# A change to a kernel

A Trainium2 kernel in raw Bass. Each change is traced through the code before it is run; then its result is given, and at the end why.

## The inputs

From the reference program:

~~~python
D_MODEL = 1024
BATCH = 1
SEQ = 512
DEPTH = 1
CHUNK = 64
POOL_GROUPS = 4
POOL_WINDOWS = (2, 4, 8, 16)
POOL_WIDTH = D_MODEL // 2
POOL_GROUP_DIM = POOL_WIDTH // POOL_GROUPS
SB_HEAD_DIM = 64
SB_HEADS = D_MODEL // 128
SB_WIDTH = SB_HEADS * SB_HEAD_DIM
SB_BLOCK = 128
MEM_LEN = 256
X_HEADS = 4
X_HEAD_DIM = D_MODEL // 16
X_WIDTH = X_HEADS * X_HEAD_DIM
N_BRANCHES = 3
D_FF = -(-8 * D_MODEL // (3 * 256)) * 256
RMS_EPS = 1e-6
IN_WIDTH = POOL_WIDTH + 3 * SB_WIDTH + X_WIDTH + N_BRANCHES * D_MODEL
DEPTH_2 = 2
N_MIXERS = 2
N_HGRN_LAYERS = (DEPTH_2 + 1) // 2
N_MLA_LAYERS = DEPTH_2 // 2
HGRN_EXPAND = 128
HGRN_HEADS = D_MODEL // HGRN_EXPAND
HGRN_VDIM = D_MODEL // HGRN_HEADS
HGRN_CHUNK = 64
MLA_HEADS = D_MODEL // 128
MLA_NOPE = 128
MLA_ROPE = 64
MLA_QK_HEAD = MLA_NOPE + MLA_ROPE
MLA_V_HEAD = 128
MLA_Q_LORA = D_MODEL // 4
MLA_KV_LORA = D_MODEL // 4
ROPE_THETA = 10000.0
Q_BLOCK = 128
D_FF_2 = 2816
FFN_CONV = 3
_drawn_inputs = setup_inputs
def setup_inputs(seed=0):
    out = dict(first_inputs(seed))
    for name, value in second_inputs(seed + 1).items():
        if name != "x":
            out[name + "_2"] = value
    return out
def setup_inputs(seed=0):
    import zlib
    import numpy as np
    out = dict(_drawn_inputs(seed))
    spreads = {}
    factors = {'pool_scale': 3.601,
     'norm_mem': 8.0,
     'norm_mix_post': 3.002,
     'norm_ffn_pre': 2.834,
     'norm_ffn_post': 4.221,
     'norm_mix_2': 5.392,
     'norm_ffn_2': 4.335,
     'hgrn_out_norm_2': 7.423,
     'mla_q_a_norm_2': 8.0,
     'mla_kv_a_norm_2': 8.0,
     'mla_q_norm_2': 8.0,
     'mla_k_norm_2': 8.0,
     'ffn_conv_b_2': 8.0}
    for name, (base, spread) in spreads.items():
        noise = np.random.default_rng([zlib.crc32(name.encode()), seed]).standard_normal(out[name].shape)
        drawn = base * np.exp(spread * noise) if base else spread * noise
        out[name] = __import__('jax').numpy.asarray(drawn.astype(out[name].dtype))
    for name, factor in factors.items():
        out[name] = (out[name] * factor).astype(out[name].dtype)
    return out
~~~

## The kernel

This version passes the check below. Parts that the changes do not touch are left out, as marked.

~~~python
from contextlib import ExitStack
import numpy as np
import concourse.bass as bass
from concourse import mybir
P = 128
S = 512
D = 1024
KD = D // P
M = 256
FF = 2816
NFF = FF // P
GROUPS = (12, NFF - 12)
EPS = 1e-6
NEG = -1.0e30
TB = S // P
TILE = S
BLOCKS = 8
UNIT = BLOCKS * P
# ... lines 19 to 45 left out
class Count:
# ... lines 47 to 49 left out
    def mark(self):
        return Mark(self, self.a, self.b)
# ... lines 52 to 60 left out
class Schedule:
# ... lines 62 to 66 left out
        self.split_ahead = False
# ... lines 68 to 73 left out
        self.last = {}
        self.unit_a, self.unit_b = 0, 0
    def done(self, ins, name, by=1):
        c = self.c[name]
        if ins is not None:
            ins.then_inc(c.sem, by)
        c.a += by
        return Mark(c, c.a, c.b)
    def wait(self, eng, *marks):
        for mk in marks:
            if mk is not None:
                self.wait_value(eng, mk.count.sem, mk.a, mk.b)
# ... lines 86 to 101 left out
    def loop(self, n, body):
        before = {k: (c.a, c.b) for k, c in self.c.items()}
        unit, last, table = self.unit_a, dict(self.last), self.table
# ... lines 105 to 114 left out
        carried = {k: mk for k, mk in self.last.items() if mk is not None and last.get(k) is not mk}
        for k, mk in carried.items():
            ahead = last.get(k)
            if ahead is not None and not (ahead.count is mk.count and ahead.a <= mk.a - step[names[id(mk.count)]]):
                for e in engines:
                    self.wait(e, ahead)
        for k, c in self.c.items():
            c.a, c.b = before[k][0], step[k]
        self.unit_a, self.unit_b = unit, unit_step
        self.last = dict(last)
# ... lines 125 to 128 left out
        if self.real is None:
# ... lines 130 to 135 left out
        for k, c in self.c.items():
            c.a, c.b = before[k][0] + n * step[k], 0
        self.unit_a, self.unit_b = unit + n * unit_step, 0
        for k, mk in self.last.items():
            if mk is not None and mk.b:
                self.last[k] = Mark(mk.count, mk.a + (n - 1) * mk.b, 0)
class Memory:
    def __init__(self, nc, ctx):
# ... lines 144 to 148 left out
        self.nh = sb("normed_high", KD * TILE, F32R)
        self.nl = sb("normed_low", KD * TILE, F32R)
        self.par = sb("parameters", NCOL)
        self.big = sb("scratch", 20 * TILE)
        self.bigr = sb("operands_high_low", 2 * 12 * TILE, F32R)
        self.ss = sb("sum_of_squares", TILE)
        self.sq = sb("squares", 2 * TILE)
        self.rstd = sb("rstd", TILE)
        self.rstd2 = self.big[:, 19 * TILE:20 * TILE]
# ... lines 158 to 173 left out
    def gb(self, b, w=512, off=0):
        return self.g_bank[:, b * 512 + off:b * 512 + off + w]
    def ab(self, b, w=512, off=0):
        return self.a_bank[:, b * 512 + off:b * 512 + off + w]
HI_LEAD = 3
def hi_split(s, lead=HI_LEAD):
    m, act = s.m, s.act
    u, ub = s.unit_a + lead, s.unit_b
    if u >= s.n_units:
        return
    j = u % SLOTS
    w = UNIT_S if s.short(u) else UNIT
    s.wait_value(act, m.s_raw[j], 16 * (u // SLOTS + 1), 16 * (ub // SLOTS))
    s.wait_value(act, s.c["use"].sem, Count.START + u - SLOTS + 1, ub)
    ins = act.activation(m.wh[:, j * UNIT:j * UNIT + w], m.raw[:, j * UNIT:j * UNIT + w], ACT.Copy)
    s.done(ins, "hi")
def begin_unit(s):
    u, ub = s.unit_a, s.unit_b
    if s.split_ahead:
        s.split_ahead = False
    else:
        hi_split(s)
    s.wait_value(s.pe, s.c["hi"].sem, Count.START + u + 1, ub)
    s.wait_value(s.pe, s.m.s_lo, u + 1, ub)
    return (u % SLOTS) * UNIT
def end_unit(s, ins):
    s.unit_a += 1
    return s.done(ins, "use")
def products(s, out, base, pairs, start=True, stop=True):
    m, ins = s.m, None
    for n, (blk, xh, xl) in enumerate(pairs):
        c = base + blk * P
        for k, (w, x) in enumerate(((m.wh, xh), (m.wl, xh), (m.wh, xl))):
            ins = s.pe.matmul(out, w[:, c:c + P], x, start=start and n == 0 and k == 0,
                              stop=stop and n == len(pairs) - 1 and k == 2, skip_group_check=True)
    return ins
def full_tile(s, bank, xh, xl, width=TILE):
    if s.ready:
        return s.ready.pop(0)
    for pe in tile_quarters(s, bank, xh, xl, width):
        pass
    return pe
def tile_quarters(s, bank, xh, xl, width=TILE):
    base = begin_unit(s)
    s.wait(s.pe, s.last.get(("g", bank)))
    pairs = [(kb, xh[:, kb * width:(kb + 1) * width], xl[:, kb * width:(kb + 1) * width]) for kb in range(KD)]
    for k in range(0, KD, 2):
        ins = products(s, s.m.gb(bank, width), base, pairs[k:k + 2], start=k == 0, stop=k == KD - 2)
        yield end_unit(s, ins) if k == KD - 2 else None
def add_square(s, src, j, first, marks, width=TILE):
    m = s.m
    sl = m.sq[:, (j % 2) * TILE:(j % 2) * TILE + width]
    s.wait(s.act, *marks)
    if first:
        s.wait(s.act, s.last.get("ss"))
        sq = s.done(s.act.activation(m.ss[:, 0:width], src, ACT.Square), "act")
# ... lines 230 to 232 left out
    sq = s.done(s.act.activation(sl, src, ACT.Square), "act")
    def add():
        s.wait(s.dve, sq, s.last["ss_sum"])
        su = s.done(s.dve.tensor_tensor(m.ss[:, 0:width], m.ss[:, 0:width], sl, ALU.add), "dve")
# ... lines 237 to 239 left out
def make_rstd(s, out, size, bank, ss=None, ss_mark=None, width=TILE):
    m = s.m
    own = ss is None
    ss = m.ss[:, 0:width] if own else ss
    ps = bank[0][:, 0:width]
    s.wait(s.pe, s.last["ss_sum"] if own else ss_mark, s.last.get(bank[1]))
    mm = s.done(s.pe.matmul(ps, m.col("ones", 0, P), ss, start=True, stop=True), "pe")
    if own:
        s.last["ss"] = mm
    s.tables(LOGEXP)
    s.wait(s.act, mm)
    ln = s.done(s.act.activation(out, ps, ACT.Ln, bias=m.col("eps"), scale=1.0 / size), "act")
    s.last[bank[1]] = ln
    s.wait(s.act, ln)
    return s.done(s.act.activation(out, out, ACT.Exp, scale=-0.5), "act"), mm
def split(s, high, low, src, mark, key=None):
    s.wait(s.act, mark, s.last.get(key) if key else None)
    hi = s.done(s.act.activation(high, src, ACT.Copy), "act")
    s.wait(s.dve, hi, mark)
    lo = s.done(s.dve.tensor_tensor(low, src, high.bitcast(F32), ALU.subtract), "dve")
    return hi, lo
def operand_tile(s, gain, j, marks):
    m = s.m
    sl = slice(j * TILE, (j + 1) * TILE)
    return make_operand(s, m.h[:, sl], m.nh[:, sl], m.nl[:, sl], m.col(gain, j), j, marks + (s.last.get("n_read"),))
def make_operand(s, src, hi, lo, gain, j, marks, width=TILE):
    s.wait(s.act, *marks)
    a = s.done(s.act.activation(hi, src, ACT.Identity, scale=gain), "act")
    add = add_square(s, src, j, j == 0, marks, width)
    def rest():
        s.wait(s.dve, a)
        s.last[("n", j)] = s.done(s.dve.scalar_tensor_tensor(out=lo, in0=src, scalar=gain, in1=hi.bitcast(F32),
                                                             op0=ALU.mult, op1=ALU.subtract), "dve")
# ... lines 273 to 298 stand in the diff
    if scale == 1.0:
        ins = s.dve.tensor_tensor(dst, ps, rstd, ALU.mult)
    else:
        ins = s.dve.scalar_tensor_tensor(out=dst, in0=ps, scalar=scale, in1=rstd, op0=ALU.mult, op1=ALU.mult)
    d = s.done(ins, "dve")
    s.last[key] = d
    s.last["rstd_read"] = d
    return d
def A(s, k):
    return (s.m.ab(k), ("a", k))
def G(s, k):
    return (s.m.gb(k), ("g", k))
def attend_banks_free(s):
    s.wait(s.pe, *(s.last.get(("a", k)) for k in range(4)))
def project_out(s, xh, xl, into):
    for j in range(KD):
        pe = full_tile(s, j % 4, xh, xl)
        into(j, s.m.gb(j % 4), pe, ("g", j % 4))
# ... lines 317 to 322 left out
    s.last[key] = a
    operand_tile(s, gain, j, (a,))()
def keep_branch(s, j, ps, pe, key, acc=None):
    m = s.m
    f = m.big[:, j * TILE:(j + 1) * TILE]
    if acc is None:
# ... lines 329 to 333 left out
    s.last[key] = a
    add_square(s, f, j, j == 0, (a,))()
    return a
def post_norm_add(s, gain, next_gain):
    m = s.m
    s.wait(s.act, s.last.get("rstd2_read"))
    r, _ = make_rstd(s, m.rstd2, D, A(s, 3))
    rest = lambda: None
    for j in range(KD):
        sl = slice(j * TILE, (j + 1) * TILE)
        f, h = m.big[:, sl], m.h[:, sl]
        s.wait(s.dve, r)
        a = s.done(s.dve.scalar_tensor_tensor(out=f, in0=f, scalar=m.col(gain, j), in1=m.rstd2, op0=ALU.mult,
                                              op1=ALU.mult), "dve")
        s.last["rstd2_read"] = a
# ... lines 349 to 351 left out
        before, rest = rest, operand_tile(s, next_gain, j, (a,))
        before()
    rest()
def feed_forward(s, conv, read_out, during=None):
    m = s.m
    y = [m.big[:, (8 + k) * TILE:(9 + k) * TILE] for k in range(4)]
    tile0 = 0
    wide_start(s)
    for group, n in enumerate(GROUPS):
        def up_pair(k, idx):
            for half in range(2):
                b = 2 * k + half
                pe = full_tile(s, b, m.nh, m.nl)
                ps, out = m.gb(b), y[b]
                if conv is None:
                    d = scaled(s, out, ps, pe, ("g", b), free=("y", b))
# ... lines 368 to 370 left out
                    else:
                        t = y[2 * k]
                        s.wait(s.dve, d, gate)
                        prod = s.done(s.dve.tensor_tensor(t, t, out, ALU.mult), "dve")
                else:
# ... lines 376 to 392 left out
                    else:
                        s.wait(s.dve, gate, e)
                        prod = s.done(s.dve.tensor_tensor(y[2 * k], y[2 * k], out, ALU.mult), "dve")
                        s.last[("y", b)] = prod
            cols = bass.ds(idx * TILE, TILE)
            low = bass.ds(idx * TILE + 12 * TILE, TILE)
            _, lo = split(s, m.bigr[:, cols], m.bigr[:, low], y[2 * k], prod, "ff_read")
# ... lines 400 to 410 left out
        def down_unit(k, idx, open_bank=False):
            base, marks = begin_unit(s), []
            xh = m.bigr[:, bass.ds(idx * TILE, TILE)]
            xl = m.bigr[:, bass.ds(idx * TILE + 12 * TILE, TILE)]
            for b in range(KD):
                ps, key = G(s, b) if b < 4 else A(s, b - 4)
                if open_bank:
                    s.wait(s.pe, s.last.get(key))
                ins = products(s, ps, base, [(b, xh, xl)], start=open_bank, stop=k == n - 1)
                if k == n - 1 and b < KD - 1:
                    marks.append(s.done(ins, "pe"))
            marks.append(end_unit(s, ins))
# ... lines 423 to 428 left out
        if s.unit_a + 4 * rounds + HI_LEAD > s.n_units:
# ... lines 430 to 438 left out
        for j in range(KD):
            ps, key = (G(s, j) if j < 4 else A(s, j - 4))
# ... lines 441 to 443 left out
def to_tokens(s, dst, src, mark, bank, key):
    m, nb = s.m, src.shape[1] // P
    s.wait(s.pe, mark, s.last.get(bank[1]))
    for b in range(nb):
        ins = s.pe.transpose(bank[0][:, b * P:(b + 1) * P], src[:, b * P:(b + 1) * P], m.col("ident", 0, P))
# ... lines 449 to 451 left out
    s.last[bank[1]] = e
    return e
def copy_out(s, dst, bank, pe, key=None, scale=1.0):
    s.wait(s.act, pe, s.last.get(key) if key else None)
    e = s.done(s.act.activation(dst, bank[0][:, 0:dst.shape[1]], ACT.Copy, scale=scale), "act")
    s.last[bank[1]] = e
    return e
def memory_products(s):
    m = s.m
    mem = m.big[:, 4 * TILE:8 * TILE]
# ... lines 462 to 464 left out
    s.wait_value(s.dve, m.s_mem, 16, 0)
    high, low = m.bigr[:, 0:KD * M], m.bigr[:, KD * M:2 * KD * M]
    rest = lambda: None
    for j in range(KD):
# ... lines 469 to 490 stand in the diff
        s.wait(s.dve, last, s.last.get("pool_ab"), s.last.get("pool_out"))
        s.done(s.dve.tensor_copy(dst[:, 0:w], src[:, 0:w]), "dve")
        last = s.done(s.dve.tensor_tensor(dst[:, w:S], src[:, w:S], src[:, 0:S - w], ALU.add), "dve")
        src, dst = dst, (b if dst is a else a)
    s.wait(s.dve, last)
    edge = s.done(s.dve.tensor_tensor(src[:, 0:16], src[:, 0:16], m.col("pool_edge", 16 * g, 16), ALU.mult), "dve")
    s.wait(s.dve, edge)
    mix = s.done(s.dve.scalar_tensor_tensor(out=src, in0=src, scalar=1.0 / (2 << g), in1=p, op0=ALU.mult,
                                            op1=ALU.subtract), "dve")
    def finish():
        s.wait(s.pe, mix, s.last.get(("g", bank)))
        mm = s.done(s.pe.matmul(m.gb(bank), m.col("w_mix", g * P, P), src, start=True, stop=True), "pe")
        s.last["pool_ab"] = mm
        s.wait(s.act, mm)
        y = s.done(s.act.activation(dst, m.gb(bank), ACT.Identity, scale=m.col("pool_scale", g)), "act")
        s.last[("g", bank)] = y
        o = (2 * KD * M) + g * TILE
        _, lo = split(s, m.bigr[:, o:o + TILE], m.bigr[:, o + 4 * TILE:o + 5 * TILE], dst, y)
        s.last["pool_out"] = s.last["rstd2_read"] = lo
    return finish
def memory_attention(s):
    m = s.m
    keys, vals = m.big[:, 0:2 * M], m.big[:, 4 * M:6 * M]
    xq = m.big[:, 4 * TILE:6 * TILE]
    prob = m.big[:, 6 * TILE:8 * TILE]
    pt = m.big[:, 8 * TILE:16 * TILE]
    for e in (s.act, s.dve, s.pe):
        s.wait_value(e, m.s_par, 16, 0)
    for j in range(2):
        pe = full_tile(s, j, m.nh, m.nl)
# ... lines 521 to 526 stand in the diff
            r, tile = 64 * (h % 2), h // 2
            out = m.ab(h % 2, M, (h // 2) * M)
            ins = s.pe.matmul(out, xq[r:r + 64, tile * TILE + tb * P:tile * TILE + (tb + 1) * P],
                              keys[r:r + 64, tile * M:(tile + 1) * M], start=h < 2, stop=h >= 2, skip_group_check=True)
        mm = s.done(ins, "pe")
        s.wait(s.dve, mm, s.last.get("x_small"))
        sc = m.a_bank[:, 0:4 * M].rearrange("p (h m) -> p h m", h=4)
# ... lines 534 to 537 left out
        for h in range(4):
            e = s.done(s.act.activation(prob[:, h * M:(h + 1) * M], m.a_bank[:, h * M:(h + 1) * M], ACT.Exp,
                                        bias=nb[:, h:h + 1], scale=0.125, accum_out=sm[:, h:h + 1]), "act")
        s.last[("a", 0)] = s.last[("a", 1)] = e
        s.wait(s.dve, e)
        d = s.done(s.dve.reciprocal(sm, sm), "dve")
        s.wait(s.dve, d)
        for h in range(4):
# ... lines 546 to 552 stand in the diff
        t = s.done(ins, "pe")
        s.last["prob"] = t
        s.wait(s.act, t)
# ... lines 556 to 562 stand in the diff
        for h in (2 * j, 2 * j + 1):
            k = (h % 2) * 2 + h // 2
            r = 64 * (h % 2)
            for mb in range(2):
                ins = s.pe.matmul(m.a_bank[r:r + 64, j * 512:(j + 1) * 512],
                                  vals[:, j * M + mb * P + r:j * M + mb * P + r + 64],
                                  pt[:, (2 * k + mb) * TILE:(2 * k + mb + 1) * TILE], start=mb == 0, stop=mb == 1,
                                  skip_group_check=True)
        mm = s.done(ins, "pe")
        s.wait(s.act, s.last["mem_read"])
# ... lines 573 to 578 stand in the diff
    s.wait(s.pe, s.last["x_out"])
    for u in range(2):
        base = begin_unit(s)
        for k in range(4):
            s.wait(s.pe, s.last.get(("g", k)))
            pairs = [(2 * k + kb, m.bigr[:, kb * TILE:(kb + 1) * TILE], m.bigr[:, (2 + kb) * TILE:(3 + kb) * TILE])
                     for kb in range(2)]
            ins = products(s, m.gb(k), base, pairs)
            if k < 3:
                pe = s.done(ins, "pe")
            else:
                pe = end_unit(s, ins)
# ... lines 591 to 593 left out
def stick_breaking(s):
    m = s.m
    c0 = KD * TILE
    q, k, vt = (m.big[:, c0 + n * TILE:c0 + (n + 1) * TILE] for n in range(3))
    vtok = m.big[:, c0 + 3 * TILE:c0 + 4 * TILE]
    c1 = c0 + 4 * TILE
    lg = [m.big[:, c1 + n * ZW:c1 + (n + 1) * ZW] for n in range(2)]
# ... lines 601 to 603 left out
    o_high, o_low = 2 * KD * M + 8 * TILE, 2 * KD * M + 12 * TILE
    def body(i):
        for n, (dst, scale) in enumerate(((q, 0.125), (k, 1.0), (vt, 1.0))):
            pe = full_tile(s, n, m.nh, m.nl)
            e = scaled(s, dst, m.gb(n), pe, ("g", n), scale, ("sb", n))
        e_v = to_tokens(s, vtok, vt, e, A(s, 3), "vtok")
        s.last[("sb", 2)] = e_v
        def scores(hh):
            r = 64 * hh
            s.wait(s.pe, e, s.last.get(("a", 0)))
            for kb in (0, 1, 3, 2):
                w = S - kb * P
                s.pe.matmul(zb[:, ZOFF[kb]:ZOFF[kb] + w], k[r:r + 64, kb * P:(kb + 1) * P], q[r:r + 64, kb * P:S],
                            start=kb != 3, stop=False, skip_group_check=True)
            for kb in range(TB):
                ins = s.pe.matmul(zb[:, ZOFF[kb]:ZOFF[kb] + P], m.col("ident", 0, P), m.col("sb_mask", 0, P),
                                  start=False, stop=False, skip_group_check=True)
            return s.done(ins, "pe")
        def softplus(hh, mm):
            x = lg[hh]
            s.wait(s.act, mm, s.last.get(("lg", hh)))
# ... lines 625 to 632 left out
        def suffix(hh, d):
            x = lg[hh]
            s.wait(s.pe, d)
            for kb in range(TB):
                for j in range(kb, TB):
                    lhs = m.col("neg_tri" if j == kb else "neg_ones", 0, P)
                    o = ZOFF[kb] + (j - kb) * P
                    ins = s.pe.matmul(zb[:, o:o + S - j * P], lhs, x[:, ZOFF[j]:ZOFF[j] + S - j * P], start=False,
                                      stop=False, skip_group_check=True)
            mm = s.done(ins, "pe")
            s.tables(LOGEXP)
            s.wait(s.act, mm)
# ... lines 645 to 647 left out
        def values(hh, e3):
# ... lines 649 to 655 left out
            mm = s.done(ins, "pe")
# ... lines 657 to 699 left out
        base = begin_unit(s)
        pooled(0, ctxs[0], base)
        s.last["merged"] = pooled(1, ctxs[1], base)
        mm = values(1, x1)
        s.last[("sb", 0)] = s.last[("sb", 1)] = s.last["vtok"] = mm
        _, lo = split(s, m.bigr[:, bass.ds(i * TILE + o_high, TILE)], m.bigr[:, bass.ds(i * TILE + o_low, TILE)],
# ... lines 706 to 712 left out
def merge_branches(s):
    m = s.m
    o_high, o_low = 2 * KD * M + 8 * TILE, 2 * KD * M + 12 * TILE
    for j in range(0, KD, 2):
# ... lines 717 to 724 left out
        base = begin_unit(s)
        s.wait(s.pe, s.last["sb_out"])
        for n in range(2):
# ... lines 728 to 741 left out
            sl = slice((j + n) * TILE, (j + n + 1) * TILE)
            _, lo = split(s, m.bigr[:, sl], m.bigr[:, (j + n + 8) * TILE:(j + n + 9) * TILE], y, t)
# ... lines 744 to 746 left out
def first_block(s):
# ... lines 748 to 752 left out
    for j in range(KD):
        before, rest = rest, operand_tile(s, "g_mix_pre", j, ())
# ... lines 755 to 792 left out
def recurrence(s):
# ... lines 794 to 805 left out
    def next_fq():
        for bank, name in enumerate(("f_pe", "q_pe")):
            for mark in tile_quarters(s, bank, m.nh, m.nl):
                if mark is not None:
                    s.last[name] = mark
                yield
# ... lines 812 to 849 left out
        (x0, x1), (k0_, _), (_, q1) = halves(x, w), halves(key, w), halves(qs, w)
# ... lines 851 to 853 left out
    def pair_scores(left, right, mark, bank):
        s.wait(s.pe, mark, s.last.get(("a", bank)))
        for c in range(TB):
            ins = s.pe.matmul(m.ab(bank, P, c * P), left[:, c * P:(c + 1) * P], right[:, c * P:(c + 1) * P],
                              start=c == 0, stop=c == TB - 1, skip_group_check=True)
        return s.done(ins, "pe")
    def keep_own(bank):
        mask = m.col("ident", 0, P).bitcast(U32).unsqueeze(1).broadcast_to([P, TB, P])
        d = s.done(s.dve.copy_predicated(blocks(diag), mask, blocks(m.ab(bank))), "dve")
        s.last[("a", bank)] = d
        s.last["diag_sum"] = d
    def keep_level(n, bank):
        w, pairs = LEVELS[n], P // (2 * LEVELS[n])
        mask = halves(m.col("levels", n * P, P), w)[1].bitcast(U32)
        if pairs == 1:
            mask = mask.broadcast_to([P, TB, w])
        else:
            mask = mask.unsqueeze(1).broadcast_to([P, TB, pairs, w])
        part = lambda ap: blocks(ap).rearrange("p c (n a w) -> p c n a w", a=2, w=w)[:, :, :, 1, :]
        d = s.done(s.dve.copy_predicated(part(diag), mask, part(m.ab(bank))), "dve")
# ... lines 874 to 877 left out
    def cross_factors(e_q, c):
        s.wait(s.act, c)
        e = s.done(s.act.activation(eg, cum, ACT.Exp), "act")
        last = blocks(cum)[:, :, P - 1:P].broadcast_to([P, TB, P])
# ... lines 882 to 891 left out
    def cross_scores(d):
        s.wait(s.pe, d, s.last.get(("a", 1)), s.last.get(("a", 2)))
        for kk, qq, out, first in ((kb_[:, 0:P], qf[:, P:2 * P], 0, 1), (k0, qf[:, 2 * P:3 * P], 128, 0),
# ... lines 895 to 897 left out
            ins = s.pe.matmul(m.ab(1, P, out), kk, qq, start=bool(first), stop=False, skip_group_check=True)
        mm = s.done(ins, "pe")
        s.wait(s.act, mm)
        e = s.done(s.act.activation(cross, m.ab(1, 768), ACT.Copy), "act")
        s.last[("a", 1)] = s.last[("a", 2)] = e
        s.last["cross_ready"] = e
    def attend(i):
        s.wait(s.pe, s.last["vtok_ready"], s.last["diag_sum"], s.last["cross_ready"], s.last.get(("a", 3)))
        for c in range(TB):
            s.pe.matmul(m.ab(3, P, c * P), vtok[:, c * P:(c + 1) * P], diag[:, c * P:(c + 1) * P], start=c == 0,
                        stop=False, skip_group_check=True)
        for c, a, b in ((0, 0, 384), (1, 384, 640), (2, 640, 768)):
            ins = s.pe.matmul(m.ab(3, b - a, (c + 1) * P), vtok[:, c * P:(c + 1) * P], cross[:, a:b], start=False,
                              stop=c == 2, skip_group_check=True)
        mm = s.done(ins, "pe")
        s.last["vtok"] = s.last["attended"] = mm
        s.wait(s.act, mm, s.last.get("ss"), s.last.get("o"))
        q = s.done(s.act.activation(m.ss[:, :], m.ab(3), ACT.Square), "act")
        oc = s.done(s.act.activation(o, m.ab(3), ACT.Copy), "act")
        s.last[("a", 3)] = oc
        return q, oc
    def finish(i, q, oc):
        s.wait(s.act, s.last.get("rstd2_read"))
        r, mm2 = make_rstd(s, m.rstd2, P, A(s, 1), m.ss[:, :], q)
        s.last["ss"] = mm2
        s.wait(s.dve, r, oc)
        d = s.done(s.dve.scalar_tensor_tensor(out=o, in0=o, scalar=m.col("g_hgrn_out"), in1=m.rstd2,
                                              op0=ALU.mult, op1=ALU.mult), "dve")
        s.last["rstd2_read"] = d
        s.wait(s.dve, d, s.last["sg_ready"])
        d = s.done(s.dve.tensor_tensor(o, o, sg, ALU.mult), "dve")
        s.last["sg"] = d
# ... lines 930 to 936 stand in the diff
        pe = full_tile(s, 2, m.nh, m.nl)
        if before is not None:
            qo = attend(before)
        v = scaled(s, vt, m.gb(2), pe, ("g", 2), free="vt")
        f = factors(0, exps[0])
        exps[2] = distances(2)
        pe_gate = full_tile(s, 3, m.nh, m.nl)
        s.wait(s.pe, k_in)
        own = pair_scores(key, qs, e_q, 0)
        marks = pair_scores(xs[0], xs[0], f, 3)
        s.last[("xs", 0)] = marks
        f = factors(1, exps[1])
        if before is not None:
# ... lines 950 to 959 stand in the diff
        crossed = cross_factors(e_q, c)
        for n in range(1, len(LEVELS)):
            if n > 1:
                f = factors(n, exps[n])
            s.wait(s.dve, marks, s.last["diag_sum"])
            if n + 2 < len(LEVELS):
                exps[n + 2] = distances(n + 2)
            else:
                carry_wait()
# ... lines 969 to 994 stand in the diff
    cos, sin = m.big[:, 18 * TILE:19 * TILE], m.big[:, 19 * TILE:20 * TILE]
    ang, k = m.big[:, 16 * TILE:17 * TILE], m.big[:, 17 * TILE:18 * TILE]
    pos = cos.bitcast(I32)
    R = slice(0, 64)
# ... lines 999 to 1020 left out
    s.wait(s.act, d, s.last.get("rstd2_read"))
# ... lines 1022 to 1027 left out
def latent_attention(s):
    m = s.m
    t = lambda k, n=1: m.big[:, k * TILE:(k + n) * TILE]
    cos, sin = t(18), t(19)
    lat_high, lat_low = m.bigr[:, 0:4 * TILE], m.bigr[:, 4 * TILE:8 * TILE]
    R = slice(0, 64)
    kr, krsq = t(0), t(1)
    def rotate(dst, src, mark, bank, tmp):
        s.wait(s.pe, mark, s.last.get(bank[1]))
        mm = s.done(s.pe.matmul(bank[0], m.col("swap", 0, P), src, start=True, stop=True), "pe")
        s.wait(s.dve, mark, s.last["rope"])
        d2 = s.done(s.dve.tensor_tensor(dst[R, :], src[R, :], cos[R, :], ALU.mult), "dve")
        s.wait(s.dve, mm)
        d = s.done(s.dve.tensor_tensor(tmp[R, :], bank[0][R, :], sin[R, :], ALU.mult), "dve")
        s.last[bank[1]] = d
        s.wait(s.dve, d, d2)
        return s.done(s.dve.tensor_tensor(dst[R, :], dst[R, :], tmp[R, :], ALU.add), "dve")
    for j in range(5):
        pe = full_tile(s, j % 4, m.nh, m.nl)
        dst = t(2 + j) if j < 4 else kr
        e = scaled(s, dst, m.gb(j % 4), pe, ("g", j % 4))
        if j < 4:
            add_square(s, dst, j, j % 2 == 0, (e,))()
            if j % 2:
                s.wait(s.act, s.last.get("latent_read"))
                r, _ = make_rstd(s, t(11), 256, A(s, 3))
                for k in (j - 1, j):
# ... lines 1055 to 1058 left out
                    sl = slice(k * TILE, (k + 1) * TILE)
                    _, lo = split(s, lat_high[:, sl], lat_low[:, sl], t(2 + k), d, "ff_read")
# ... lines 1061 to 1079 left out
    def short_tile(bank, blk0):
        base = begin_unit(s)
# ... lines 1082 to 1085 left out
    def front_products():
# ... lines 1087 to 1091 left out
        dq = s.done(s.dve.tensor_tensor(sqq, sqq, sqt, ALU.add), "dve")
# ... lines 1093 to 1096 left out
        dk = s.done(s.dve.tensor_tensor(sqk, sqk, krsq, ALU.add), "dve")
# ... lines 1098 to 1106 left out
    def front_stats(dq, dk, e1):
        s.wait(s.act, s.last.get("rstd_read"))
        r, mm = make_rstd(s, rq, MLA_SIZE, G(s, 0), sqq, dq)
        s.last["ss"] = mm
        r2, mm = make_rstd(s, rk, MLA_SIZE, G(s, 1), sqk, dk)
# ... lines 1112 to 1117 left out
        s.done(s.dve.scalar_tensor_tensor(out=qn, in0=qn, scalar=m.col("g_q", 0), in1=rq, op0=ALU.mult,
                                          op1=ALU.mult), "dve")
# ... lines 1120 to 1130 left out
    def scores():
        s.wait(s.pe, s.last["front"])
        marks = []
        for qb in range(TB):
            s.wait(s.pe, s.last.get(("a", qb)))
            n = (qb + 1) * P
            s.pe.matmul(m.ab(qb, n), qn[:, qb * P:n], kn[:, 0:n], start=True, stop=False, skip_group_check=True)
        s.wait(s.pe, s.last["front_rotary"])
        for qb in range(TB):
            n = (qb + 1) * P
            qsl = slice(qb * P, n)
            s.pe.matmul(m.ab(qb, n), qrr[R, qsl], krn[R, 0:n], start=False, stop=False, skip_group_check=True)
            ins = s.pe.matmul(m.ab(qb, P, qb * P), m.col("ident", 0, P), m.col("mla_mask", 0, P), start=False,
                              stop=True, skip_group_check=True)
            marks.append(s.done(ins, "pe"))
        s.last["qk_read"] = marks[-1]
        return marks
    def softmax(marks):
        mx, nb, sm = (small[:, o:o + TB] for o in (0, 4, 8))
        s.wait(s.dve, s.last.get("mla_small"))
        maxima = []
        for qb in range(TB):
            s.wait(s.dve, marks[qb])
            d = s.done(s.dve.tensor_reduce(mx[:, qb:qb + 1], m.ab(qb, (qb + 1) * P), AX_X, ALU.max), "dve")
            s.wait(s.dve, d)
            maxima.append(s.done(s.dve.tensor_scalar(nb[:, qb:qb + 1], mx[:, qb:qb + 1], -scale, None, ALU.mult), "dve"))
        exps = []
        for qb in range(TB):
            s.wait(s.act, maxima[qb], s.last.get("prob"))
            e = s.done(s.act.activation(probs[qb], m.ab(qb, (qb + 1) * P), ACT.Exp, bias=nb[:, qb:qb + 1],
                                        scale=scale, accum_out=sm[:, qb:qb + 1]), "act")
            s.last[("a", qb)] = e
            exps.append(e)
        s.wait(s.dve, exps[-1])
        d = s.done(s.dve.reciprocal(sm, sm), "dve")
        s.wait(s.dve, d)
        for qb in range(TB):
            d = s.done(s.dve.tensor_scalar(probs[qb], probs[qb], sm[:, qb:qb + 1], None, ALU.mult), "dve")
        s.last["mla_small"] = d
        return d
    def transpose_probs(d):
        s.wait(s.pe, d, s.last.get(("a", 0)), s.last.get(("a", 1)), s.last.get(("a", 2)))
        for qb in range(TB):
            for kb in range(qb + 1):
                ins = s.pe.transpose(m.ab(0, P, ZOFF[kb] + (qb - kb) * P), probs[qb][:, kb * P:(kb + 1) * P],
                                     m.col("ident", 0, P))
        tr = s.done(ins, "pe")
        s.last["prob"] = tr
        s.wait(s.act, tr, s.last.get("pt"))
        e = s.done(s.act.activation(pt, m.ab(0, ZW), ACT.Copy), "act")
        s.last[("a", 0)] = s.last[("a", 1)] = s.last[("a", 2)] = e
        return e
    def attend(e):
        s.wait(s.pe, e, s.last["vtok_ready"], s.last.get(("a", 3)))
        for kb in range(TB):
            w = S - kb * P
            ins = s.pe.matmul(m.ab(3, w, kb * P), vtok[:, kb * P:(kb + 1) * P], pt[:, ZOFF[kb]:ZOFF[kb] + w],
                              start=kb == 0, stop=kb == 3, skip_group_check=True)
        mm = s.done(ins, "pe")
        s.last["pt"] = s.last["vtok"] = mm
        return mm
    def keep_output(i, mm):
        _, lo = split(s, m.bigr[:, bass.ds(i * TILE + 8 * TILE, TILE)], m.bigr[:, bass.ds(i * TILE + 16 * TILE, TILE)],
                      m.ab(3), mm)
        s.last[("a", 3)] = lo
        s.last["mla_out"] = lo
    front_norms(*front_stats(*front_products()))
    values_to_tokens()
    def body(i):
        d = softmax(scores())
        f = front_products()
        e = transpose_probs(d)
        f = front_stats(*f)
        mm = attend(e)
        front_norms(*f, lambda: keep_output(i, mm))
# ... lines 1206 to 1219 stand in the diff
    conv_feed_forward(s, 0, "g_mix2_1", lambda: rope_tables(s))
    wide_start(s)
    latent_attention(s)
    project_out(s, m.bigr[:, 8 * TILE:16 * TILE], m.bigr[:, 16 * TILE:24 * TILE],
                lambda j, ps, pe, key: residual_add(s, j, ps, pe, key, "g_ffn2_1"))
    s.last["ff_read"] = s.last["n_read"]
    conv_feed_forward(s, 1)
def conv_feed_forward(s, layer, gain=None, during=None):
    def read_out(group, j, ps, pe, key):
# ... lines 1229 to 1234 left out
        s.last[key] = a
        if group:
            s.outputs.append(a)
        elif j == KD - 1:
            s.last["h"] = a
    feed_forward(s, layer, read_out, during)
def weight_units(w):
    full, short = [], []
    def tile(mat, c, width=P):
        x = mat[:, c:c + width].reshape(-1, P, width).transpose(1, 0, 2)
        return np.pad(x, ((0, 0), (0, 0), (0, P - width))) if width < P else x
    def ffn(w_in, w_down):
        t0 = 0
        for n in GROUPS:
            for j in range(t0, t0 + n):
                full.extend((tile(w_in, j * P), tile(w_in, FF + j * P)))
            for j in range(t0, t0 + n):
                full.append(w_down[j * P:(j + 1) * P].reshape(P, KD, P))
# ... lines 1253 to 1257 left out
    for u in range(2):
        full.append(np.concatenate([tile(w["w_x_o"][0], (4 * u + k) * P) for k in range(4)], axis=1))
    for i in range(4):
        full += [tile(w_in, 512 * (n + 1) + i * P) for n in range(3)]
        for j in (2 * i, 2 * i + 1):
            full += [tile(w_in, gates + b * D + j * P) for b in (0, 2)]
        full.append(np.concatenate([tile(w["w_pool_o"][0], j * P) for j in (2 * i, 2 * i + 1)], axis=1))
    for j in range(0, KD, 2):
        full += [tile(w_in, gates + D + k * P) for k in (j, j + 1)]
        full.append(np.concatenate([tile(w["w_sb_o"][0], k * P) for k in (j, j + 1)], axis=1))
# ... lines 1268 to 1270 left out
    for h in range(KD):
        if h == 0:
            full += [tile(hgrn, part * D) for part in (1, 0)]
        full += [tile(hgrn, part * D + h * P) for part in (2, 3)]
        if h < KD - 1:
            full += [tile(hgrn, part * D + (h + 1) * P) for part in (1, 0)]
# ... lines 1277 to 1280 left out
    before = len(full)
# ... lines 1282 to 1286 left out
    return full, short, before
def packed(parts, width):
    out = np.empty((len(parts), P, width), np.float32)
    for n, x in enumerate(parts):
        out[n] = x.reshape(P, width)
# ... lines 1292 to 1334 left out
def run_schedule(nc, ctx, mem, active, real, n_full, before):
    s = Schedule(nc, ctx, mem, active, real)
    s.n_units = n_full + N_SHORT
    s.short = lambda u: before <= u < before + N_SHORT
    s.outputs = []
# ... lines 1340 to 1347 stand in the diff
    return s
def build(nc, n_full, before):
    dram = lambda name, shape, dt=F32, kind="ExternalInput": nc.dram_tensor(name, shape, dt, kind=kind).ap()
    x = dram("x_tiles", (P, KD * TILE))
    memory = dram("memory_tiles", (P, KD * M))
# ... lines 1353 to 1357 left out
    with ExitStack() as ctx:
        m = Memory(nc, ctx)
        block = ctx.enter_context(nc.Block())
        outputs = run_schedule(nc, ctx, m, "none", None, n_full, before).outputs
        segments = ((0, before, w_full, 0, UNIT), (before, N_SHORT, w_short, 0, UNIT_S),
                    (before + N_SHORT, n_full - before, w_full, before, UNIT))
        def over_units(eng, body):
            for first, n, src, index, width in segments:
                peel = SLOTS if first == 0 else 0
                rounds = (n - peel) // SLOTS
                for k in range(peel):
                    body(first + k, 0, src, index + k, width)
                with eng.Fori(0, rounds) as i:
                    for k in range(SLOTS):
                        body(first + peel + k, i * SLOTS, src, index + peel + k, width)
                for k in range(peel + rounds * SLOTS, n):
                    body(first + k, 0, src, index + k, width)
        @block.sync
        def _(sp):
            sp.dma_start(m.par[:, 0:FIRST_COLS], par[:, 0:FIRST_COLS]).then_inc(m.s_gains, 16)
            sp.dma_start(m.big[:, 4 * TILE:8 * TILE], memory).then_inc(m.s_mem, 16)
            def load(u, ahead, src, index, width):
                j = u % SLOTS
                if u >= SLOTS:
                    sp.wait_ge(m.s_lo, ahead + (u - SLOTS + 1))
                sp.dma_start(m.raw[:, j * UNIT:j * UNIT + width], src[bass.ds(ahead + index, 1)]
                             .rearrange("a p n -> (a p) n")).then_inc(m.s_raw[j], 16)
                if u == WIDE - 1:
                    sp.dma_start(m.h[:, :], x).then_inc(m.s_x, 16)
                if u == SLOTS - 1:
                    sp.dma_start(m.par[:, FIRST_COLS:NCOL], par[:, FIRST_COLS:NCOL]).then_inc(m.s_par, 16)
                    sp.dma_start(m.big[0:64, 18 * TILE:19 * TILE].bitcast(I32), pos).then_inc(m.s_pos, 16)
            over_units(sp, load)
            for j, mark in enumerate(outputs):
                sp.wait_ge(mark.count.sem, mark.a)
                sl = slice(j * TILE, (j + 1) * TILE)
                sp.dma_start(out[:, sl], m.h[:, sl]).then_inc(m.s_out, 16)
            sp.wait_ge(m.s_out, 16 * KD)
        @block.gpsimd
        def _(pool):
            def low(u, ahead, src, index, width):
                j = u % SLOTS
                pool.wait_ge(m.sems["hi"], ahead + (Count.START + u + 1))
                sl = slice(j * UNIT, j * UNIT + width)
                pool.tensor_tensor(m.wl[:, sl], m.raw[:, sl], m.wh[:, sl].bitcast(F32), ALU.subtract)\
                    .then_inc(m.s_lo, 1)
            over_units(pool, low)
        @block.scalar
        def _(act):
            run_schedule(nc, ctx, m, "act", act, n_full, before)
        @block.vector
        def _(dve):
            run_schedule(nc, ctx, m, "dve", dve, n_full, before)
        @block.tensor
        def _(pe):
            run_schedule(nc, ctx, m, "pe", pe, n_full, before)
def kernel(**inputs):
# ... lines 1415 to 1417 left out
    full, short, before = weight_units(w)
# ... lines 1419 to 1431 left out
~~~

## The check

Each version is built for the chip and then run in the instruction-level simulator with its race detector on. The run must end, and the outputs must be finite and agree with the reference within bounds. A version can fail by a data race, a semaphore race, a deadlock, NaN or inf, wrong values, a read of memory that it has not written, or a refusal by the build. The simulator fills memory that was never written with NaN and refuses most reads of bytes that still belong to an earlier tile.

## Change 1, to the kernel above

~~~diff
--- before.py
+++ after.py
@@ -273,26 +273,29 @@
         add()
     return rest
 WIDE = 3
-def wide_start(s, xh=None, xl=None, width=TILE, rstd=None):
-    m = s.m
-    xh, xl = (m.nh, m.nl) if xh is None else (xh, xl)
-    bases = []
+def wide_tiles(s, xh, xl, mark):
+    m, bases = s.m, []
     for _ in range(WIDE):
         bases.append(begin_unit(s))
         s.unit_a += 1
     for b in range(WIDE):
         s.wait(s.pe, s.last.get(("g", b)))
     for kb in range(KD):
-        sl = slice(kb * width, (kb + 1) * width)
-        s.wait(s.pe, s.last[("n", kb)])
+        sl = slice(kb * TILE, (kb + 1) * TILE)
+        s.wait(s.pe, mark(kb))
         for b, base in enumerate(bases):
-            ins = products(s, m.gb(b, width), base, [(kb, xh[:, sl], xl[:, sl])], start=kb == 0, stop=kb == KD - 1)
+            ins = products(s, m.gb(b), base, [(kb, xh[:, sl], xl[:, sl])], start=kb == 0, stop=kb == KD - 1)
             if kb == KD - 1:
                 s.ready.append(s.done(ins, "use"))
-    hi_split(s)
-    s.split_ahead = True
+        if kb == KD - 1:
+            hi_split(s)
+            s.split_ahead = True
+        yield
+def wide_start(s):
+    for _ in wide_tiles(s, s.m.nh, s.m.nl, lambda kb: s.last[("n", kb)]):
+        pass
     s.wait(s.act, s.last.get("rstd_read"))
-    s.last["rstd"], _ = make_rstd(s, m.rstd[:, 0:width], D, A(s, 3), width=width)
+    s.last["rstd"], _ = make_rstd(s, s.m.rstd[:, :], D, A(s, 3))
 def scaled(s, dst, ps, pe, key, scale=1.0, free=None):
     s.wait(s.dve, pe, s.last["rstd"], s.last.get(free) if free else None)
     rstd = s.m.rstd[:, 0:dst.shape[1]]
@@ -469,22 +472,34 @@
         sl = slice(j * M, (j + 1) * M)
         before, rest = rest, make_operand(s, mem[:, sl], high[:, sl], low[:, sl], m.col("g_mem", j), j, (), M)
         before()
+        if j % 2 and j // 2 < HI_LEAD:
+            hi_split(s, j // 2)
     rest()
-    wide_start(s, high, low, M)
     for j in range(4):
-        pe = full_tile(s, j, high, low, M)
-        d = scaled(s, m.big[:, j * M:(j + 1) * M], m.gb(j, M), pe, ("g", j))
-    s.last["mem_read"], s.last["mem_kv"] = pe, d
+        base = begin_unit(s)
+        for kb in range(KD):
+            s.wait(s.pe, s.last[("n", kb)])
+            sl = slice(kb * M, (kb + 1) * M)
+            ins = products(s, m.ab(j // 2, M, (j % 2) * M), base, [(kb, high[:, sl], low[:, sl])],
+                           start=kb == 0 and j % 2 == 0, stop=kb == KD - 1)
+        pe = end_unit(s, ins)
+    s.last["mem_read"] = pe
+    s.last["mem_rstd"], _ = make_rstd(s, m.rstd2[:, 0:M], D, A(s, 3), width=M)
 def memory_values(s):
     m = s.m
+    s.wait(s.dve, s.last["mem_rstd"], s.last["mem_read"])
+    for j in range(4):
+        d = s.done(s.dve.tensor_tensor(m.big[:, j * M:(j + 1) * M], m.ab(j // 2, M, (j % 2) * M), m.rstd2[:, 0:M],
+                                       ALU.mult), "dve")
+    s.last["mem_kv"] = s.last[("a", 0)] = s.last[("a", 1)] = s.last["rstd2_read"] = d
     for j in range(2):
         s.last["mem_vals"] = to_tokens(s, m.big[:, (4 + j) * M:(5 + j) * M], m.big[:, (2 + j) * M:(3 + j) * M],
                                        s.last["mem_kv"], A(s, 2), None)
-def pool_group(s, g):
-    m = s.m
+def pool_bank(g):
+    return (g + 2) % 4
+def pool_group(s, g, pe):
+    m, bank = s.m, pool_bank(g)
     p, a, b = m.big[:, 16 * TILE:17 * TILE], m.big[:, 17 * TILE:18 * TILE], m.rstd2
-    bank = (g + 2) % 4
-    pe = full_tile(s, bank, m.nh, m.nl)
     src, dst, last = p, a, scaled(s, p, m.gb(bank), pe, ("g", bank))
     for k in range(g + 1):
         w = 1 << k
@@ -521,6 +536,7 @@
         e = scaled(s, xq[:, j * TILE:(j + 1) * TILE], m.gb(j), pe, ("g", j))
     s.wait(s.pe, e, s.last["mem_kv"])
     mx, nb, sm = m.small[:, 0:4], m.small[:, 4:8], m.small[:, 8:12]
+    pool_pe, pool_end = full_tile(s, pool_bank(0), m.nh, m.nl), lambda: None
     for tb in range(TB):
         s.wait(s.pe, s.last.get(("a", 0)), s.last.get(("a", 1)))
         for h in range(4):
@@ -546,7 +562,11 @@
             d = s.done(s.dve.tensor_scalar(prob[:, h * M:(h + 1) * M], prob[:, h * M:(h + 1) * M],
                                            sm[:, h:h + 1], None, ALU.mult), "dve")
         s.last["x_small"] = d
-        pool_end = pool_group(s, tb)
+        group_pe = pool_pe
+        if tb < TB - 1:
+            pool_pe = full_tile(s, pool_bank(tb + 1), m.nh, m.nl)
+        pool_end()
+        pool_end = pool_group(s, tb, group_pe)
         s.wait(s.pe, d, s.last.get(("a", 2)), s.last.get(("a", 3)))
         for k in range(8):
             ins = s.pe.transpose(m.ab(2 + k // 4, P, (k % 4) * P), prob[:, k * P:(k + 1) * P], m.col("ident", 0, P))
@@ -556,7 +576,6 @@
         dst = pt.rearrange("p (k t) -> p k t", k=8)[:, :, tb * P:(tb + 1) * P]
         e = s.done(s.act.activation(dst, m.a_bank[:, 1024:2048].rearrange("p (k t) -> p k t", k=8), ACT.Copy), "act")
         s.last[("a", 2)] = s.last[("a", 3)] = e
-        pool_end()
     s.wait(s.pe, e)
     for j in range(2):
         s.wait(s.pe, s.last.get(("a", j)))
@@ -573,6 +592,7 @@
         _, lo = split(s, m.bigr[:, j * TILE:(j + 1) * TILE], m.bigr[:, (2 + j) * TILE:(3 + j) * TILE], m.ab(j), mm)
         s.last[("a", j)] = lo
     s.last["x_out"] = lo
+    pool_end()
 def cross_branch_out(s):
     m = s.m
     y = m.big[:, 0:KD * TILE]
@@ -930,7 +950,7 @@
         _, lo = split(s, m.bigr[:, bass.ds(i * TILE, TILE)], m.bigr[:, bass.ds(i * TILE + 8 * TILE, TILE)], o, d,
                       "ff_read")
         s.last["o"] = lo
-    def head(i, before=None, after=True):
+    def head(i, before=None, after=next_fq):
         e_q, k_in, c = gate_chain(i, before is not None)
         s.wait(s.dve, c)
         exps = {0: distances(0), 1: distances(1)}
@@ -950,10 +970,9 @@
             finish(before, *qo)
         s.last["sg_in"] = scaled(s, sg, m.gb(3), pe_gate, ("g", 3), free="sg")
         s.last["vtok_ready"] = s.last["vt"] = to_tokens(s, vtok, vt, v, A(s, 2), "vtok")
-        if after:
-            ahead = next_fq()
-            for _ in range(3):
-                next(ahead)
+        ahead = after()
+        for _ in range(3):
+            next(ahead)
         s.wait(s.dve, own, s.last.get("attended"), s.last["diag"])
         carry_wait()
         keep_own(0)
@@ -969,26 +988,28 @@
             keep_level(n - 1, 3 if n % 2 else 0)
             marks = pair_scores(xs[n % 3], xs[n % 3], f, 0 if n % 2 else 3)
             s.last[("xs", n % 3)] = marks
-            if after and n < 6:
+            if n < 5 or after is next_fq and n < 6:
                 next(ahead)
             if n == 1:
                 cross_scores(crossed)
         s.wait(s.dve, marks, s.last["diag_sum"])
         carry_wait()
         keep_level(len(LEVELS) - 1, 3)
+        return ahead
     s.tables(LOGEXP)
     attend_banks_free(s)
     project_fq()
     head(0)
     s.loop(KD - 2, lambda i: head(i + 1, i))
-    head(KD - 1, KD - 2, after=False)
+    out = head(KD - 1, KD - 2, lambda: wide_tiles(s, m.bigr[:, 0:8 * TILE], m.bigr[:, 8 * TILE:16 * TILE],
+                                                  lambda kb: s.last["o"]))
     s.last[("a", 2)] = s.last[("a", 1)]
     s.last["n_read"] = s.last["sg_in"]
     s.tables(SILU)
     s.wait(s.act, s.last["sg_in"])
     s.last["sg_ready"] = s.done(s.act.activation(sg, sg, ACT.Silu), "act")
     finish(KD - 1, *attend(KD - 1))
-    s.last["o_out"] = s.last["o"]
+    next(out)
 MLA_SIZE = 192
 def rope_tables(s):
     m = s.m
@@ -1206,14 +1227,22 @@
         values_to_tokens()
     s.loop(KD - 2, body)
     body(KD - 2)
-    keep_output(KD - 1, attend(transpose_probs(softmax(scores()))))
-    s.wait(s.pe, s.last["mla_out"])
+    d = softmax(scores())
+    out = wide_tiles(s, m.bigr[:, 8 * TILE:16 * TILE], m.bigr[:, 16 * TILE:24 * TILE], lambda kb: s.last["mla_out"])
+    for _ in range(4):
+        next(out)
+    e = transpose_probs(d)
+    next(out)
+    next(out)
+    mm = attend(e)
+    next(out)
+    keep_output(KD - 1, mm)
+    next(out)
 def second_block(s):
     m = s.m
     wide_start(s)
     lower_bounds(s)
     recurrence(s)
-    s.wait(s.pe, s.last["o_out"])
     project_out(s, m.bigr[:, 0:8 * TILE], m.bigr[:, 8 * TILE:16 * TILE],
                 lambda j, ps, pe, key: residual_add(s, j, ps, pe, key, "g_ffn2_0"))
     s.last["ff_read"] = s.last["n_read"]
@@ -1340,8 +1369,6 @@
     for name, owner in (("pe", "pe"), ("act", "act"), ("dve", "dve"), ("hi", "act"), ("use", "pe")):
         if owner == active:
             real.sem_inc(mem.sems[name], Count.START)
-    for u in range(HI_LEAD):
-        hi_split(s, u)
     first_block(s)
     second_block(s)
     assert s.unit_a == s.n_units, (s.unit_a, s.n_units)
~~~

### Trace

1. Hunks in order.
 - `wide_tiles` replaces the body of `wide_start`. It is a generator that begins three units, then yields once per `kb`. It touches g banks 0..2, "hi", "use" and `s.ready`.
 - `memory_products` gains `hi_split(s, j // 2)` and writes four tiles into a banks 0 and 1. Its rstd goes to `rstd2[:, 0:M]` through a bank 3.
 - `memory_values` does the scaling from a banks 0 and 1 into `big[:, 0:4*M]`.
 - `pool_group` takes its mark from outside, and the tile is produced a step earlier.
 - `memory_attention` moves `pool_end()` one trip later, the last after `x_out`.
 - The recurrence's last head runs `wide_tiles` over `bigr` inside the level loop.
 - `latent_attention` does the same around its last softmax.
 - `second_block` loses `s.wait(s.pe, s.last["o_out"])`; the prologue loop of `hi_split` goes.

2. Is the prologue replaced? With `unit_a` = 0, j = 1, 3, 5 give `hi_split(s, 0)`, `1`, `2`; j = 7 gives 3, which is not below `HI_LEAD`. Then `begin_unit` for unit 0 splits unit 3. Units 0, 1, 2, 3 are split in order, so the "hi" counts match `Count.START + u + 1`.

3. Do the two groups in one a bank clear each other? j = 0 has start at kb = 0, clearing the bank's bits and writing columns 0:256. j = 1 never starts, so its first product finds clear bits in 256:512 and overwrites. This is the Trainium skill's idiom on PSUM: only the first group in the bank uses `first_mm`, with disjoint columns. j = 2, 3 repeat it in bank 1. `s.wait(s.pe, s.last[("n", kb)])` orders the operands. Four units are used, as before. Closed.

4. Is the scaling in `memory_values` legal and ordered? Each `tensor_tensor` has one PSUM input and one SBUF input (`rstd2`). `s.wait(s.dve, s.last["mem_rstd"], s.last["mem_read"])` covers both. The mark d is set on ("a", 0), ("a", 1) and "rstd2_read". The call site is in the left-out part of `first_block`; `memory_attention` waits on "mem_kv", and to_tokens waits on it too.

5. Does the pool pipeline collide? At tb = 0, the tile for group 0 goes to bank 2, the next to bank 3, and `pool_end` is a no-op. At tb = 1, group 2's tile goes to bank 0, then group 0's finish multiplies into bank 2 and waits on ("g", 2). `pool_end()` precedes `pool_group`, so "pool_ab" and "pool_out" are set before the next group overwrites a and b: `s.wait(s.dve, last, s.last.get("pool_ab"), s.last.get("pool_out"))`. At tb = 3 no new tile is asked for, and the final finish comes after the loop. Closed.

6. `wide_start` itself: three begins, eight kb steps, then the extra split. ACT queues hi_split for U+3, U+4, U+5 before the PE products finish, but the ("n", kb) marks come from instructions already ahead of them on ACT. Even if ACT stalls on "use", PE reaches kb = 7. Nothing in that form makes the products wait on later ACT work.

7. Is that still true in the recurrence's last head? Let the three units be U, U+1, U+2. The first `next(ahead)` runs all three `begin_unit` calls; `split_ahead` is False, since the earlier begins consumed it. ACT therefore gets hi_split for U+3, U+4, U+5. Each one waits `s.c["use"].sem, Count.START + u - SLOTS + 1`, so splitting U+5 needs units through U+5-SLOTS finished. For this not to involve U, SLOTS must be at least 6.

8. What is SLOTS? Its line is left out, so it is bounded by space. In KiB per partition: `nh` 16, `nl` 16, `big` 40, `bigr` 48, `ss` 2, `sq` 4, `rstd` 2, and h (KD tiles) 16. That sums to 144. Each slot needs `raw`, `wh`, `wl` of 1024 four-byte words: 12. Could they alias? A reload of raw waits only for `m.s_lo`, while PE still reads wh and wl until "use", so they cannot share bytes. Six slots give 72, total 216 before `par`. The Trainium skill's SBUF page gives about 208 usable of 224 active. Also `par` holds at least ones, ident, two masks, neg_tri, neg_ones, swap, four w_mix blocks and seven levels: 18 × 128 words, 9 KiB, so even 224 is exceeded. SLOTS is at most 5.

9. With 5 slots, hi_split(U+5) waits for unit U done. With 4, hi_split(U+4) already waits for U, and U+5 for U+1. The bound `u >= s.n_units` does not return early, since feed-forward and the MLA units follow.

10. When does unit U finish? `s.ready.append(s.done(ins, "use"))` is reached only at kb = 7. Count the yields: three nexts after to_tokens give kb 0, 1, 2; `n < 5` gives n = 1..4, kb 3..6. The eighth is `next(out)` after `finish(KD - 1, *attend(KD - 1))`. At that point `mark(kb)` is the new `s.last["o"]`, the DVE low half of head 7's output.

11. What does that mark need from ACT? `attend` issues `ACT.Square` and `ACT.Copy`; `finish` issues Ln and Exp through make_rstd, then split's `ACT.Copy`. All of them stand in ACT program order after the first `next(ahead)`, therefore behind the blocked hi_split. The Trainium skill's PSUM page has the ScalarE queue as strict FIFO, so they cannot pass it.

12. The cycle: ACT's hi_split waits for "use" of unit U; PE's kb = 7 products wait for "o"; "o" waits for ACT instructions behind hi_split. Could earlier increments satisfy it? "use" has exactly one increment per finished unit, and unit U's is the missing one. No other engine raises it.

13. Does the older `next_fq` suffer the same? It begins one unit at a time, so its split of U+3 needs U+3-SLOTS, which is U-1 or earlier. That does not block, and this is where the new three-unit form differs.

14. The MLA tail has the same shape. `wide_tiles` starts before `transpose_probs`, whose `ACT.Copy` and the final `keep_output` come behind the three splits, and kb = 7 waits on the new "mla_out". It would block too, but later.

15. Removed `o_out` wait: each kb's wait on "o" covers operands kb 0..6 from head 6 and kb 7 from head 7. No fault there.

16. Weighing: the memory and pool changes close. The first fault met is the certain stall in the recurrence's last head, on every schedule, for any SLOTS that fits. The forecast is a deadlock, with ACT on "use", PE on "o" and the weight stream behind them. The remaining doubt is that SLOTS was bounded from space rather than read.

Verdict before the run: it deadlocks (chance of passing: 7 in 100).

### Result

The version deadlocked.

~~~text
DeadlockException: Deadlock detected!
simulate(): machine quiescent with 16 timeline(s) still parked — deadlock:
  core 0 I-11272: parked on SemWait { wait: SyncWait { sync_type: semaphore, id: 105, ant_name: Some("s_weights_low"), wait_mode: sem_ge_reg, wait_value: None, wait_reg: Some("SP_tmp_88") }, receive_overhead_ns: 0 }
  core 0 I-1344: parked on SemWait { wait: SyncWait { sync_type: semaphore, id: 104, ant_name: Some("s_use"), wait_mode: sem_ge_imm, wait_value: Some(259), wait_reg: None }, receive_overhead_ns: 8 }
  core 0 I-255: parked on SemWait { wait: SyncWait { sync_type: semaphore, id: 103, ant_name: Some("s_hi"), wait_mode: sem_ge_reg, wait_value: None, wait_reg: Some("Pool_tmp_252") }, receive_overhead_ns: 35 }
  core 0 I-3807: parked on SemWait { wait: SyncWait { sync_type: semaphore, id: 101, ant_name: Some("s_act"), wait_mode: sem_ge_imm, wait_value: Some(509), wait_reg: None }, receive_overhead_ns: 7 }
[cut]
~~~

## Trying a fix

Steps 9 to 12 found it. `s_use` 259 is likely ACT's held split and `s_act` 509 likely a consumer behind it; Pool waits on `s_hi`, SP on `s_weights_low`. The rest is cut. Splits that need unit U must follow the last mark's ACT work, at both generator callers.

~~~diff
--- before.py
+++ after.py
@@ -276,5 +276,7 @@
 def wide_tiles(s, xh, xl, mark):
     m, bases = s.m, []
-    for _ in range(WIDE):
+    for n in range(WIDE):
+        if HI_LEAD + n >= SLOTS:
+            s.split_ahead = True
         bases.append(begin_unit(s))
         s.unit_a += 1
@@ -289,5 +291,6 @@
                 s.ready.append(s.done(ins, "use"))
         if kb == KD - 1:
-            hi_split(s)
+            for lead in range(min(SLOTS, HI_LEAD + WIDE) - WIDE, HI_LEAD + 1):
+                hi_split(s, lead)
             s.split_ahead = True
         yield
~~~

Early splits now stop at U+SLOTS-1, which needs at most unit U-1; units U to U+2 were split before. The held splits run in order at kb = 7, after the ACT work behind "o" or "mla_out", so each unit is still split once and the "hi" counts hold. No memory is added. The risk left is a fault in the recurrence or MLA tail that the stall hid, or a left-out line that relies on the earlier splits. Chance of passing: 85 in 100.

The patched version passed the check.

The pass confirms the cause and, for the path run, the patch, which cures the fault; it was not run on a chip, and neither interleaved site was tested alone. `wide_tiles` has three printed callers, so "both generator callers" means the two interleaved ones. In `wide_start` no ACT instruction stands between the begins and kb = 7, so its ACT order is unchanged. The held splits could not start before unit U finished anyway.

## Why change 1 failed

The rule is the Trainium skill's, on its PSUM page: the ScalarE queue is strict FIFO, so a wait queued early holds every later ACT instruction. Before change 1, `wide_start` also split three ahead, but its products needed only ACT work queued earlier, and `next_fq` begins one unit at a time. A chip would hang too, by the same FIFO rule; not run.

The trace in hindsight. The forecast was right. Steps 7 to 12 decided it: the three early splits, then ACT order.

Step 16's "PE on "o"" is false. `cross_scores` and `attend` precede kb = 7 on PE, and cross_factors' `ACT.Exp` is queued behind the splits, so PE likely parks at `cross_scores` or earlier (part of `cross_factors` is left out). It cannot pass `attend`, whose printed wait on "cross_ready" needs the `ACT.Copy` of `cross_scores`, also behind the splits. Step 11's list omits that `ACT.Exp` and that `ACT.Copy`, though the cycle stands.

Step 8 rests on left-out lines for SLOTS and the column count; its sum (144 + 72 + 9 = 225 KiB) recounts. The deadlock fits that bound but prints no SLOTS. With six or more slots the patch's lines would change no split, so its pass bears the bound out. Step 14's second stall, in the MLA tail, is real by the code but was not run separately; the patched version removes it with the same lines.

To carry over. When a change queues a wait earlier on an in-order engine queue, as a weight prefetch does with its slot-reuse wait, check whether what it waits for depends, through other engines too, on an instruction queued later on that same engine.
